# A change to a kernel

A Trainium2 kernel in raw Bass. Each change is traced through the code before it is run; then its result is given, and at the end why.

## The inputs

From the reference program:

~~~python
D_MODEL = 2048
BATCH = 1
SEQ = 256
DEPTH = 1
MLA_HEADS = 8
MLA_Q_RANK = 512
MLA_KV_RANK = 256
MLA_NOPE_DIM = 128
MLA_ROPE_DIM = 64
MLA_V_DIM = 128
MLA_QK_DIM = MLA_NOPE_DIM + MLA_ROPE_DIM
MLA_Q_BLOCK = 128
MOBA_HEADS = 8
MOBA_HEAD_DIM = 128
MOBA_BLOCK = 256
MOBA_TOPK = 3
MOBA_Q_CHUNK = 32
MLA_WIDTH = MLA_HEADS * MLA_V_DIM
MOBA_WIDTH = MOBA_HEADS * MOBA_HEAD_DIM
MIX_WIDTH = MLA_WIDTH + MOBA_WIDTH
IN_SPLITS = (MLA_Q_RANK, MLA_KV_RANK, MLA_ROPE_DIM, MOBA_WIDTH, MOBA_WIDTH, MOBA_WIDTH)
IN_PROJ_DIM = sum(IN_SPLITS)
FFN_DIM = 5632
ROPE_THETA = 10000.0
NORM_EPS = 1e-6
NEG_INF = -1e30
kernel_name = "hymba_mla_moba_macaron_block"
_drawn_inputs = setup_inputs
def setup_inputs(seed: int = 0) -> dict:
    key = jax.random.key(seed)
    ks = jax.random.split(key, 24)
    def w(k, fan_in, fan_out):
        return jax.random.normal(k, (DEPTH, fan_in, fan_out), jnp.float32) * fan_in ** -0.5
    def g(k, n):
        return 1.0 + 0.02 * jax.random.normal(k, (DEPTH, n), jnp.float32)
    return {
        "x": jax.random.normal(ks[0], (BATCH, SEQ, D_MODEL), jnp.float32),
        "ffn1_pre_g": g(ks[1], D_MODEL),
        "ffn1_w_gate": w(ks[2], D_MODEL, FFN_DIM),
        "ffn1_w_up": w(ks[3], D_MODEL, FFN_DIM),
        "ffn1_w_down": w(ks[4], FFN_DIM, D_MODEL),
        "ffn1_post_g": g(ks[5], D_MODEL),
        "mix_pre_g": g(ks[6], D_MODEL),
        "w_in": w(ks[7], D_MODEL, IN_PROJ_DIM),
        "mla_q_norm_g": g(ks[8], MLA_Q_RANK),
        "mla_kv_norm_g": g(ks[9], MLA_KV_RANK),
        "mla_w_uq": w(ks[10], MLA_Q_RANK, MLA_HEADS * MLA_QK_DIM),
        "mla_w_ukv": w(ks[11], MLA_KV_RANK, MLA_HEADS * (MLA_NOPE_DIM + MLA_V_DIM)),
        "mla_out_g": g(ks[12], MLA_WIDTH),
        "moba_out_g": g(ks[13], MOBA_WIDTH),
        "w_out": w(ks[14], MIX_WIDTH, D_MODEL),
        "mix_post_g": g(ks[15], D_MODEL),
        "ffn2_pre_g": g(ks[16], D_MODEL),
        "ffn2_w_gate": w(ks[17], D_MODEL, FFN_DIM),
        "ffn2_w_up": w(ks[18], D_MODEL, FFN_DIM),
        "ffn2_w_down": w(ks[19], FFN_DIM, D_MODEL),
        "ffn2_post_g": g(ks[20], D_MODEL),
    }
def setup_inputs(seed=0):
    import zlib
    import numpy as np
    out = dict(_drawn_inputs(seed))
    spreads = {}
    factors = {'ffn1_pre_g': 3.056,
     'ffn1_post_g': 4.423,
     'mla_q_norm_g': 6.387,
     'mla_kv_norm_g': 4.056,
     'mla_out_g': 22.667,
     'moba_out_g': 21.73,
     'mix_post_g': 10.629,
     'ffn2_pre_g': 19.875,
     'ffn2_post_g': 35.069}
    for name, (base, spread) in spreads.items():
        noise = np.random.default_rng([zlib.crc32(name.encode()), seed]).standard_normal(out[name].shape)
        drawn = base * np.exp(spread * noise) if base else spread * noise
        out[name] = __import__('jax').numpy.asarray(drawn.astype(out[name].dtype))
    for name, factor in factors.items():
        out[name] = (out[name] * factor).astype(out[name].dtype)
    return out
~~~

## The kernel

This version passes the check below. Parts that the changes do not touch are left out, as marked.

~~~python
from collections import namedtuple
from contextlib import ExitStack
import numpy as np
import concourse.bass as bass
from concourse import mybir
P = 128
TILES = 2
TOKENS = P * TILES
D = 2048
DC = D // P
FFN = 5632
FB = 256
N_FB = FFN // FB
FC = FFN // P
HEADS = 8
# ... lines 16 to 19 left out
BANK = 512
# ... lines 21 to 33 left out
IN_BLOCKS, UQ_BLOCKS, UKV_BLOCKS, OUT_BLOCKS = 8, 4, 4, 4
# ... lines 35 to 41 left out
OUT = UKV + UKV_BLOCKS
# ... lines 43 to 48 left out
B_UQ = B_IN + IN_BLOCKS
B_UKV = B_UQ + UQ_BLOCKS
B_OUT = B_UKV + UKV_BLOCKS
# ... lines 52 to 58 left out
T_GU2 = T_UKV + UKV_BLOCKS
# ... lines 60 to 84 left out
O_P3, O_P1, O_P7, O_P6, O_P2, O_P5, O_P4 = range(5, 12)
# ... lines 86 to 88 left out
OP_COUNT = {O_P3: 1, O_P1: 2, O_P7: 3, O_P6: 4, O_P2: 5}
OP_SLOT = {O_P1: 0, O_P3: 1, O_P7: 0, O_P6: 1, O_P5: 0, O_P2: 1, O_P4: 0}
# ... lines 91 to 93 left out
OP_BANK = {O_P1: X_BANK, O_P6: X_BANK, O_P5: X_BANK, O_P3: Y_BANK, O_P2: Y_BANK, O_P7: Z_BANK, O_P4: Z_BANK}
R11, R12, R21, R22 = range(4)
OP_RAW = {O_P1: R11, O_P3: R22, O_P7: R22, O_P6: R11, O_P5: R12, O_P2: R21, O_P4: R21}
def build_layer(nc, x, xT_in, stream, paired, gains, post_gains, rope, out):
    ctx = ExitStack()
    with ctx:
# ... lines 100 to 167 left out
        with ExitStack() as s:
            part0 = sb("part0", [P, TILES, BANK], F32, s)
# ... lines 170 to 179 left out
        rs_rows = part0[:, 0, 0:TOKENS].rearrange("p (t n) -> p t n", t=TILES)
        junk_mix = probs[:, 0, 0:256].bitcast(BF16)
        banks = ctx.enter_context(nc.psum_tensor("banks", [P, 8, BANK], F32))
# ... lines 183 to 195 left out
        piece_used = sem("piece_used")
# ... lines 197 to 205 left out
        taken = sem("taken")
# ... lines 207 to 241 left out
        probs_turned = sem("probs_turned")
# ... lines 243 to 271 left out
        def pair_act(op, a):
            if op in (O_P1, O_P2, O_P4):
                k, t = {O_P1: (0, 0), O_P2: (1, 0), O_P4: (1, 1)}[op]
# ... lines 275 to 296 left out
        def _(sp):
# ... lines 298 to 393 left out
            for n in range(UKV_BLOCKS):
# ... lines 395 to 452 left out
        def _(act):
# ... lines 454 to 456 left out
                    act.wait_ge(piece_used, pc.index - 1)
                nc.scalar.activation(w_hi[:, pc.split, 0:width], raw[:, pc.slot, 0:width], ACT.Copy)\
                  .then_inc(hi_ready, 1)
            def turn_high(turn, k, chunks=range(4)):
                if turn == 0:
                    act.wait_ge(xT_landed[k], 16)
                else:
                    act.wait_ge(quad_turned, 4 * (turn - 1) + k + 1)
                for j in chunks:
                    c = 4 * k + j
                    nc.scalar.activation(act_split(turn, c)[0], turned_chunk(turn, c), ACT.Copy,
                                         scale=gain[:, DC * turn + c:DC * turn + c + 1]).then_inc(act_hi_ready, 1)
            squares = [0]
            def square(of, scratch, tile, col):
                if squares[0]:
                    act.wait_ge(squared, squares[0])
                nc.scalar.activation(scratch, of, ACT.Square, accum_out=sumsq[:, tile, col:col + 1])\
                  .then_inc(squared, 1)
                squares[0] += 1
            def gate(stage, b, parity):
                first, job = (B_GU1, R_PRE1) if stage == GU1 else (B_GU2, R_PRE2)
                if not (isinstance(b, int) and b == 0):
                    act.wait_ge(taken, 2 * first + 2 * b)
                for t in range(TILES):
                    nc.scalar.activation(silu[:, t, :], result(parity, t)[:, 0:FB], ACT.Silu,
                                         scale=rs[:, job, t:t + 1]).then_inc(silu_ready, 1)
            def plain_high(stage, v, k):
                if k == L1 and v.first:
                    free = stage + 7
                elif k == L1:
                    free = used(stage, v.u - 1, L4)
                elif k == L2 and v.first:
                    free = stage + 8
                elif k == L2:
                    free = used(stage, v.u - 1, L5)
                else:
                    free = used(stage, v.u, {L3: L1, L4: L2, L5: L3}[k])
                turn = plain_turn(v, k)
                act.wait_ge(plain_landed[turn], plain_fills(stage, v, k) * 16)
                act.wait_ge(piece_used, free)
                nc.scalar.activation(w_hi[:, turn, :], plain_raw(v, k), ACT.Copy).then_inc(hi_ready, 1)
            def operand_high(stage, v, op):
                if op in (O_P3, O_P1, O_P2):
                    q = OP_RAW[op]
                    act.wait_ge(pair_landed[q], v.u * 16 + 16 * ffn(stage) * (UNITS - 1))
                if op == O_P3 and not v.first:
                    act.wait_ge(piece_used, used(stage, v.u - 1, O_P2))
                elif op == O_P1 and not v.first:
                    act.wait_ge(piece_used, used(stage, v.u - 1, O_P4))
                elif op == O_P7:
                    act.wait_ge(sum_ready, per_unit(stage, v.u, 3, 1))
                    act.wait_ge(op_used, per_unit(stage, v.u, 4, OP_COUNT[O_P1]))
                elif op == O_P6:
                    act.wait_ge(sum_ready, per_unit(stage, v.u, 3, 3))
                    act.wait_ge(op_used, per_unit(stage, v.u, 4, OP_COUNT[O_P3]))
                elif op == O_P5:
                    act.wait_ge(sum_ready, per_unit(stage, v.u, 3, 2))
                    act.wait_ge(op_used, per_unit(stage, v.u, 4, OP_COUNT[O_P7]))
                elif op == O_P2:
                    act.wait_ge(op_used, per_unit(stage, v.u, 4, OP_COUNT[O_P6]))
                elif op == O_P4:
                    act.wait_ge(lo_ready, made(stage, v.u, SUM4))
                    act.wait_ge(piece_used, used(stage, v.u, O_P5))
                nc.scalar.activation(op_hi[:, OP_SLOT[op], :], op_raw(op), ACT.Copy)\
                  .then_inc(hi_ready if op in MADE else op_hi_ready, 1)
            def keep_part(stage, v, to, op):
                if op == O_P1 and not v.first:
                    act.wait_ge(taken, v.u * 4 + 2 * (B_GU1 if stage == GU1 else B_GU2))
                if op in USED:
                    act.wait_ge(piece_used, used(stage, v.u, op))
                else:
                    act.wait_ge(op_used, per_unit(stage, v.u, 4, OP_COUNT[op]))
                nc.scalar.copy(to, banks[:, OP_BANK[op], :]).then_inc(part_kept, 1)
            def gate_mixed(stage, order, part, mixes):
                act.wait_ge(taken, order * 2 + 2 * (B_GU1 if stage == GU1 else B_GU2))
                for t in range(TILES):
                    act.wait_ge(block_mixed, mixes + t)
                    nc.scalar.activation(silu[:, t, :], part[:, t, 0:FB], ACT.Silu).then_inc(silu_ready, 1)
            def unit(stage, v, last=False):
                u = v.u
# ... lines 537 to 545 stand in the diff
                operand_high(stage, v, O_P5)
                keep_part(stage, v, part0[:, 1, :], O_P6)
                operand_high(stage, v, O_P2)
                plain_high(stage, v, L4)
                keep_part(stage, v, part1[:, 0, :], O_P5)
                operand_high(stage, v, O_P4)
                gate_mixed(stage, u * 2, part1, per_unit(stage, u, 4, 1))
                plain_high(stage, v, L5)
                if not last:
                    operand_high(stage, unit_behind(v), O_P3)
                keep_hidden(stage, u * 2 + 1, u * 2)
                if not last:
                    plain_high(stage, unit_behind(v), L1)
                    operand_high(stage, unit_behind(v), O_P1)
            def keep_hidden(stage, b, order):
                first = T_GU1 if stage == GU1 else T_GU2
                act.wait_ge(turned, order + (first + 1))
                nc.scalar.copy(hidT[:, bass.ds(2 * b, 2), :],
                               banks[:, 4, :].rearrange("p (c n) -> p c n", c=2)).then_inc(kept, 1)
            def gate_up(stage, turn):
                if turn == 0:
                    for j in range(4):
                        if j == 0:
                            act.wait_ge(first_landed, 16)
                        elif j == 2:
                            act.wait_ge(raw_landed[0], 16)
                        nc.scalar.activation(w_hi[:, 0, quarter(j)], raw[:, 0, quarter(j)], ACT.Copy)\
                          .then_inc(chunk_hi_ready if j < 3 else hi_ready, 1)
                        if j == 0:
                            act.wait_ge(gains_landed, 16)
                        turn_high(turn, 0, (j,))
                    act.wait_ge(raw_landed[1], 16)
                    for half in range(2):
                        cols = slice(half * PIECE // 2, (half + 1) * PIECE // 2)
                        nc.scalar.activation(w_hi[:, 1, cols], raw[:, 1, cols], ACT.Copy)\
                          .then_inc(hi_ready if half else chunk_hi_ready, 1)
                        if half == 0:
                            turn_high(turn, 1, (0, 1))
                else:
                    turn_high(turn, 0)
                turn_high(turn, 1, range(4) if turn else (2, 3))
                take_high(piece(stage + 2))
                turn_high(turn, 2)
                if turn:
                    take_high(piece(stage + 3))
                turn_high(turn, 3)
                if turn == 0:
                    for t in range(TILES):
                        take_high(piece(stage + 3 + t))
                        act.wait_ge(rows_landed[t], 16)
                        square(rows[:, t, :], junk[:, :], t, 0)
                    take_high(piece(stage + 5))
                else:
                    for t in range(TILES):
                        square(rows[:, t, :], junk[:, :], t, 0)
                    take_high(piece(stage + 4))
                    take_high(piece(stage + 5))
                act.wait_ge(rs_ready, rs_of(R_PRE1 if stage == GU1 else R_PRE2))
                gate(stage, 0, 0)
                take_high(piece(stage + 6))
                take_high(piece(stage + 7))
                keep_hidden(stage, 0, 0)
                act.wait_ge(norm_step, 5 * ffn(stage) + 5)
                act.wait_ge(piece_used, stage + 6)
                nc.scalar.copy(act_hi[:, 0:W_CHUNKS, :].rearrange("p c n -> p (c n)"),
                               normed[:, :, :, :].rearrange("p a o n -> p (a o n)")).then_inc(pair_hi_ready, 1)
                nc.scalar.copy(pair_hi[:, :, :, :], normed_sum[:, :, :, :]).then_inc(pair_hi_ready, 1)
                v = unit_at(0, 0)
                operand_high(stage, v, O_P3)
                operand_high(stage, v, O_P1)
                plain_high(stage, v, L1)
                act.wait_ge(piece_used, stage + 8)
                gate(stage, 1, 1)
                unit(stage, v)
                with act.Fori(0, (UNITS - 3) // 2) as i:
                    unit(stage, unit_at(i, 1))
                    unit(stage, unit_at(i + 1, 0))
                unit(stage, LAST_UNIT, True)
            def take_high_down(pc, n):
                act.wait_ge(raw_landed[pc.slot], 16 * (pc.fills + 1))
# ... lines 626 to 649 left out
            def down(gu_stage, stage):
                take_high_down(piece(stage), 0)
                take_high_down(piece(stage + 1), 1)
                gate_mixed(gu_stage, N_FB - 1, part0, per_unit(gu_stage, UNITS - 1, 4, 3))
# ... lines 654 to 673 left out
            def keep_qk(j):
                act.wait_ge(turned, T_QK + 1 + j)
                for t in range(TILES):
                    ins = nc.scalar.copy(qkT[:, bass.ds(4 * j, 4), tile_of(t)],
                                         banks[:, 4 + t, :].rearrange("p (h n) -> p h n", h=4))
                ins.then_inc(kept, 1)
            def latent_high(first, chunks, bank, g):
                for c in range(chunks):
                    nc.scalar.activation(lat_hi[:, first + c, :],
                                         banks[:, bank + c // 2, (c % 2) * TOKENS:(c % 2 + 1) * TOKENS],
                                         ACT.Copy, scale=gain[:, g + c:g + c + 1]).then_inc(lat_hi_ready, 1)
            def square_latent(tiles_taken, cols, col):
                act.wait_ge(taken, tiles_taken)
                for t in range(TILES):
                    square(lat[:, t, cols], junk_mix[:, 0:cols.stop - cols.start], t, col)
            def keep_q2(j):
                act.wait_ge(turned, T_UQ + j + 1)
                for t in range(TILES):
                    b = banks[:, 4 + t, :].rearrange("p (h n) -> p h n", h=4)
                    nc.scalar.copy(q2T[:, 2 * j:2 * j + 2, tile_of(t)], b[:, 0:2, :])
                    ins = nc.scalar.copy(q2pT[:, j, tile_of(t)], b[:, 2, :])
                ins.then_inc(kept, 1)
            def keep_k2(j):
                act.wait_ge(turned, T_UKV + j + 1)
                for t in range(TILES):
                    b = banks[:, 4 + t, :].rearrange("p (h n) -> p h n", h=4)
                    ins = nc.scalar.copy(k2T[:, 2 * j:2 * j + 2, tile_of(t)], b[:, 0:2, :])
                ins.then_inc(kept, 1)
            def mix_in():
                turn_high(1, 0)
                turn_high(1, 1)
                take_high(piece(IN + 2))
                turn_high(1, 2)
                take_high(piece(IN + 3))
                turn_high(1, 3)
                for t in range(TILES):
                    square(rows[:, t, :], junk[:, :], t, 0)
                take_high(piece(IN + 4), 4 * LAT)
                take_high(piece(IN + 5), 4 * LAT)
                take_high(piece(IN + 6), 4 * LAT)
                take_high(piece(IN + 7), 4 * LAT)
                act.wait_ge(turned, T_CQ + 1)
                latent_high(0, QC, 4, G_Q)
                take_high(piece(IN + 8))
                take_high(piece(IN + 9))
                square_latent(2 * B_IN + 2, slice(0, Q_RANK), 3)
                square_latent(2 * B_IN + 4, slice(Q_RANK, Q_RANK + KV_RANK), 2)
                take_high(piece(IN + 10))
                take_high(piece(IN + 11))
                act.wait_ge(turned, T_CKV + 1)
                latent_high(QC, KVC, 6, G_KV)
                nc.scalar.copy(k2pT[:, :, :], banks[:, 7, :].rearrange("p (v n) -> p v n", v=2)).then_inc(kept, 1)
                with act.Fori(0, 2) as n:
                    for e in range(2):
                        for i in range(4):
                            take_high(piece(IN + 12 + 4 * e + i, n, 8))
                        keep_qk(2 * n + e)
                for i in range(4):
                    take_high(piece(IN + 28 + i))
            def take_high_half(pc, half):
                cols = slice(half * PIECE // 2, (half + 1) * PIECE // 2)
                if half == 0:
                    act.wait_ge(raw_landed[pc.slot], 16 * (pc.fills + 1))
                    act.wait_ge(piece_used, pc.index - 1)
                ins = nc.scalar.activation(w_hi[:, pc.split, cols], raw[:, pc.slot, cols], ACT.Copy)
                if half == 1:
                    ins.then_inc(hi_ready, 1)
            def latent_up():
                uq_width = QC * 2 * (HD + ROPE)
                for j in range(UQ_BLOCKS):
                    take_high(piece(UQ + j), uq_width)
                keep_q2(0)
                take_high(piece(UKV), KVC * BANK)
                keep_q2(1)
                take_high(piece(UKV + 1), KVC * BANK)
                keep_q2(2)
                take_high(piece(UKV + 2), KVC * BANK)
                keep_q2(3)
                take_high(piece(UKV + 3), KVC * BANK)
                keep_k2(0)
# ... lines 754 to 762 stand in the diff
                act.wait_ge(shifted, u + 1)
                if u >= 2:
                    act.wait_ge(probs_turned, u - 1)
                    act.wait_ge(totalled, u - 1)
                nc.scalar.activation(probs[:, a, 0:P], masked[:, a, 0:P], ACT.Exp, bias=shift[:, a, 0:1],
                                     scale=scale, accum_out=total[:, a, 0:1])
                nc.scalar.activation(probs[:, a, P:], masked[:, a, P:], ACT.Exp, bias=shift[:, a, 1:2],
                                     scale=scale, accum_out=total[:, a, 1:2]).then_inc(probs_ready, 1)
            def keep_probs(u):
                a = u % 2
                act.wait_ge(probs_turned, u + 1)
                if u >= 2:
                    act.wait_ge(head_ready, u - 1)
                nc.scalar.copy(probsT[:, a, :], banks[:, 2 + a, 0:3 * P]).then_inc(probs_kept, 1)
            def square_heads(half, t):
                act.wait_ge(head_out, (half + 1) * HEADS)
                square(heads[:, t, half * D // 2:(half + 1) * D // 2], rot_a[:, :].bitcast(BF16), t, half)
            def attention():
                for u in range(2, 2 * HEADS + 2):
                    if u >= 3:
                        keep_probs(u - 2)
                    if u < 2 * HEADS:
                        exponentials(u)
                    if u in (HEADS, HEADS + 1):
                        take_high_half(piece(OUT), u - HEADS)
                    if u in (HEADS + 4, HEADS + 5):
                        take_high_half(piece(OUT + 1), u - HEADS - 4)
                    if u in (HEADS + 2, HEADS + 3):
                        square_heads(0, u - HEADS - 2)
                    if u in (HEADS + 6, HEADS + 7):
                        turn_high(2, 0, ((0, 1), (2, 3))[u - HEADS - 6])
                    if u == HEADS + 9:
                        turn_high(2, 1)
                for t in range(TILES):
                    square_heads(1, t)
            def square_out(n):
                for t in range(TILES):
                    if t == 0:
                        act.wait_ge(tile0_done, FC + n + 1)
                    else:
                        act.wait_ge(piece_used, OUT + 4 * n + 4)
                    square(result(n, t), junk[:, 0:BANK], t, n)
            def mix_out():
                take_high(piece(OUT + 2))
                turn_high(2, 2)
                take_high(piece(OUT + 3))
                turn_high(2, 3)
                for n in range(1, OUT_BLOCKS):
                    take_high(piece(OUT + 4 * n))
                    take_high(piece(OUT + 4 * n + 1))
                    square_out(n - 1)
                    take_high(piece(OUT + 4 * n + 2))
                    take_high(piece(OUT + 4 * n + 3))
                take_high(piece(GU2))
                square_out(OUT_BLOCKS - 1)
                take_high(piece(GU2 + 1))
            act.dma_start(gain[:, :], gains).then_inc(gains_landed, 16)
            gate_up(GU1, 0)
            down(GU1, DOWN1)
            take_high(piece(IN))
            square_down(DOWN1, 1)
            take_high(piece(IN + 1))
            mix_in()
            latent_up()
            attention()
            mix_out()
            gate_up(GU2, 3)
            down(GU2, DOWN2)
            take_high_last(piece(PIECES - 1))
            square_last()
        @block.vector
        def _(dve):
            def take_low(pc, width=PIECE):
                dve.wait_ge(hi_ready, pc.index + 1)
                nc.vector.tensor_tensor(w_lo[:, pc.split, 0:width], raw[:, pc.slot, 0:width],
                                        w_hi[:, pc.split, 0:width], ALU.subtract).then_inc(lo_ready, 1)
            def turn_low(turn, k, chunks=range(4)):
                for j in chunks:
                    c = 4 * k + j
                    if turn == 0 and k == 0:
# ... lines 843 to 848 left out
            def multiply_hidden(stage, b, parity):
# ... lines 850 to 852 left out
                for t in range(TILES):
                    dve.wait_ge(silu_ready, b * 2 + (2 * before + t + 1))
                    nc.vector.scalar_tensor_tensor(
                        out=hid[:, t, :], in0=result(parity, t)[:, FB:], scalar=rs[:, job, t:t + 1],
                        in1=silu[:, t, :], op0=ALU.mult, op1=ALU.mult).then_inc(taken, 1)
# ... lines 858 to 890 left out
            def multiply_mixed(stage, order, part, mixes):
                turns, before = (T_GU1, 0) if stage == GU1 else (T_GU2, N_FB)
                dve.wait_ge(turned, order + turns)
                for t in range(TILES):
                    dve.wait_ge(block_mixed, mixes + t)
                    dve.wait_ge(silu_ready, order * 2 + (2 * before + t + 1))
                    nc.vector.tensor_tensor(hid[:, t, :], part[:, t, FB:], silu[:, t, :], ALU.mult).then_inc(taken, 1)
            def unit(stage, v, last=False):
                u = v.u
                if not v.first:
                    mix_block(stage, u - 1, part0, 0, L5, 4)
                operand_low(stage, v, O_P7)
                if not v.first:
                    multiply_mixed(stage, u * 2 - 1, part0, per_unit(stage, u - 1, 4, 3))
# ... lines 905 to 919 left out
                join_part(part0, 0, banks[:, Y_BANK, :])
# ... lines 921 to 926 left out
                join_part(part0, 1, banks[:, Z_BANK, :])
                if not last:
                    operand_low(stage, unit_behind(v), O_P1)
# ... lines 930 to 1018 left out
            def gate_up(stage):
# ... lines 1020 to 1031 left out
                operand_low(stage, v, O_P1)
# ... lines 1033 to 1054 left out
            def down(gu_stage, stage, sums_before, gain_loads):
                base = DOWN1 if stage == DOWN1 else DOWN2 - FC
                take_low_down(piece(stage), 0, base)
                mix_block(gu_stage, UNITS - 1, part0, 0, L5, 4)
                take_low_down(piece(stage + 1), 1, base)
                multiply_mixed(gu_stage, N_FB - 1, part0, per_unit(gu_stage, UNITS - 1, 4, 3))
# ... lines 1061 to 1098 left out
            def rotate_qk(j, parity):
                dve.wait_ge(piece_used, j * 4 + (IN + 4 * 3))
                dve.wait_ge(turned, T_QK + j)
                for t in range(TILES):
                    if t == 1:
                        dve.wait_ge(taken, j * 2 + (2 * (B_IN + 2) + 1))
# ... lines 1105 to 1107 left out
                    rotate_done(a, b, to, j * 2 + (2 + t + 1)).then_inc(taken, 1)
            def scale_latent(b, width, at):
                dve.wait_ge(piece_used, IN + 4 * (b + 1))
                for t in range(TILES):
                    nc.vector.tensor_scalar(lat[:, t, at:at + width], result(b, t)[:, 0:width],
                                            rs[:, R_PRE_MIX, t:t + 1], None, ALU.mult).then_inc(taken, 1)
# ... lines 1114 to 1122 left out
            def scale_v1(n, parity):
                dve.wait_ge(piece_used, IN + 4 * (7 + n))
                for t in range(TILES):
                    nc.vector.tensor_scalar(v1[:, t, quarter(n)], result(parity, t),
                                            rs[:, R_PRE_MIX, t:t + 1], None, ALU.mult).then_inc(taken, 1)
            def mix_in():
# ... lines 1129 to 1139 left out
                dve.wait_ge(taken, 2 * B_IN + 4)
# ... lines 1141 to 1169 left out
            def split_q2(j):
                dve.wait_ge(piece_used, UQ + j + 1)
                dve.wait_ge(turned, T_UQ + j)
                for t in range(TILES):
                    if t == 1:
                        dve.wait_ge(taken, 2 * (B_UQ + j) + 1)
# ... lines 1176 to 1181 left out
                    rotate_done(a, b, to, 10 + 2 * j + t + 1).then_inc(taken, 1)
            def split_kv2(j):
                dve.wait_ge(turned, T_UKV + j)
                dve.wait_ge(piece_used, UKV + j + 1)
                for t in range(TILES):
# ... lines 1187 to 1189 left out
                    nc.vector.tensor_scalar(v2[:, t, 2 * j * HD:(2 * j + 2) * HD].rearrange("p (h n) -> p h n", h=2),
                                            of[:, :, HD:], rs[:, R_KV, t:t + 1], None, ALU.mult).then_inc(taken, 1)
# ... lines 1192 to 1336 left out
        def _(pe):
# ... lines 1338 to 1356 left out
            def dense_piece(pc, i, blk, parity, width=BANK, n_turn=None):
# ... lines 1358 to 1360 left out
                if i == 0 and not (isinstance(blk, int) and blk in (B_GU1, B_GU1 + 1)):
                    pe.wait_ge(taken, blk * 2 - 2)
# ... lines 1363 to 1392 left out
            def plain_product(stage, v, k):
# ... lines 1394 to 1396 left out
                if k == L1 and v.first:
                    pe.wait_ge(taken, 2 * blocks + 4)
# ... lines 1399 to 1412 left out
            def product(stage, v, op):
# ... lines 1414 to 1422 left out
                elif op == O_P1 and not v.first:
# ... lines 1424 to 1435 left out
                fresh = op in (O_P1, O_P3, O_P2, O_P7)
# ... lines 1437 to 1442 left out
            def unit(stage, v):
                product(stage, v, O_P3)
                product(stage, v, O_P1)
# ... lines 1446 to 1463 left out
            def turn_hidden(stage, b):
# ... lines 1465 to 1467 left out
                pe.wait_ge(taken, b * 2 + (2 * blocks + 2))
# ... lines 1469 to 1549 left out
            def turn_latent(first, chunks, bank, col, count):
                pe.wait_ge(taken, count)
                for c in range(chunks):
                    for t in range(TILES):
                        mm = nc.tensor.transpose(banks[:, bank + c // 2, (c % 2) * TOKENS + t * P:
                                                       (c % 2) * TOKENS + (t + 1) * P],
                                                 lat[:, t, col + c * P:col + (c + 1) * P], ident[:, :])
                return mm
            def turn_qk(j):
                pe.wait_ge(taken, j * 2 + (2 * (B_IN + 2) + 2))
                pe.wait_ge(kept, K_QK + j)
                for t in range(TILES):
                    for h in range(4):
                        mm = nc.tensor.transpose(banks[:, 4 + t, tile_of(h)], turn_in[:, t, tile_of(h)], ident[:, :])
                mm.then_inc(turned, 1)
            def mix_in():
                first_block(IN, B_IN, 1)
                for i in range(4):
                    dense_piece(piece(IN + 4 + i), i, B_IN + 1, 1, LAT)
                    if i == 1:
                        pe.wait_ge(act_ready, 2 * DC)
                        turn_latent(0, QC, 4, 0, 2 * B_IN + 2).then_inc(turned, 1)
                for i in range(4):
                    dense_piece(piece(IN + 8 + i), i, B_IN + 2, 0)
                    if i == 1:
                        turn_latent(QC, KVC, 6, Q_RANK, 2 * B_IN + 4)
                        pe.wait_ge(pe_rows, 2)
                        for v in range(2):
                            for t in range(TILES):
                                at = v * TOKENS + t * P
                                mm = nc.tensor.transpose(banks[:, 7, at:at + P],
                                                         turn_in[:, t, v * ROPE:v * ROPE + P], ident[:, :])
                        mm.then_inc(turned, 1)
                pe.wait_ge(lat_ready, QC)
                with pe.Fori(0, 2) as n:
                    for e in range(2):
                        for i in range(4):
                            dense_piece(piece(IN + 12 + 4 * e + i, n, 8), i, n * 2 + (B_IN + 3 + e), 1 - e)
                            if i == 1:
                                turn_qk(2 * n + e)
                for i in range(4):
                    dense_piece(piece(IN + 28 + i), i, B_IN + 7, 1)
            def latent_block(pc, blk, first, chunks, rhs, width):
                pe.wait_ge(lo_ready, pc.index + 1)
                pe.wait_ge(taken, 2 * blk - 2)
                rhs_hi, rhs_lo = rhs
                for c in range(chunks):
                    for t in range(TILES):
                        mm = three_passes(result(blk, t)[:, 0:width], lat_hi[:, first + c, tile_of(t)],
                                          lat_lo[:, first + c, tile_of(t)], rhs_hi[:, c, :], rhs_lo[:, c, :],
                                          start=(c == 0), stop=(c == chunks - 1))
                return mm
            def turn_q2(j):
                pe.wait_ge(taken, 2 * (B_UQ + j) + 2)
                pe.wait_ge(kept, K_UQ + j)
                for t in range(TILES):
                    for h in range(3):
                        mm = nc.tensor.transpose(banks[:, 4 + t, tile_of(h)], turn_in[:, t, tile_of(h)], ident[:, :])
                mm.then_inc(turned, 1)
            def turn_k2(j):
                pe.wait_ge(taken, 2 * (B_UKV + j) + 2)
                pe.wait_ge(kept, K_UKV + j)
                for t in range(TILES):
                    for h in range(2):
                        mm = nc.tensor.transpose(banks[:, 4 + t, tile_of(h)], turn_in[:, t, tile_of(h)], ident[:, :])
                mm.then_inc(turned, 1)
            def latent_up():
                width = 2 * (HD + ROPE)
                for j in range(UQ_BLOCKS):
                    pc = piece(UQ + j)
                    rhs = [cut(w, pc.split, QC, width) for w in (w_hi, w_lo)]
                    latent_block(pc, B_UQ + j, 0, QC, rhs, width).then_inc(piece_used, 1)
                    if j >= 1:
                        turn_q2(j - 1)
                for j in range(UKV_BLOCKS):
                    pc = piece(UKV + j)
                    rhs = [cut(w, pc.split, KVC, BANK) for w in (w_hi, w_lo)]
                    latent_block(pc, B_UKV + j, QC, KVC, rhs, BANK).then_inc(piece_used, 1)
                    if j == 0:
                        turn_q2(UQ_BLOCKS - 1)
                    else:
                        turn_k2(j - 1)
# ... lines 1632 to 1639 stand in the diff
                    pe.wait_ge(peaked, u - 1)
                h = u % HEADS
                for t, at in ((0, slice(0, P)), (1, slice(P, 3 * P))):
                    keys = slice(0, (t + 1) * P)
                    if u < HEADS:
                        mm = nc.tensor.matmul(s[:, at], qkT[:, h, tile_of(t)], qkT[:, HEADS + h, keys],
                                              start=True, stop=True)
                    else:
                        nc.tensor.matmul(s[:, at], q2T[:, h, tile_of(t)], k2T[:, h, keys], start=True, stop=False)
                        mm = nc.tensor.matmul(s[:, at], q2pT[:, h // 2, tile_of(t)], k2pT[:, h % 2, keys],
                                              start=False, stop=True)
                mm.then_inc(scores_ready, 1)
            def turn_probs(u):
                a = u % 2
                pe.wait_ge(probs_ready, u + 1)
                if u >= 2:
                    pe.wait_ge(probs_kept, u - 1)
                for n in range(3):
                    mm = nc.tensor.transpose(banks[:, 2 + a, tile_of(n)], probs[:, a, tile_of(n)], ident[:, :])
                mm.then_inc(probs_turned, 1)
            def weigh_values(u):
                a, h = u % 2, u % HEADS
                values = v1 if u < HEADS else v2
                cols = slice(h * HD, (h + 1) * HD)
                pe.wait_ge(probs_kept, u + 1)
                if u >= 2:
                    pe.wait_ge(head_out, u - 1)
                nc.tensor.matmul(banks[:, 4 + a, 0:P], probsT[:, a, 0:P], values[:, 0, cols], start=True, stop=True)
                nc.tensor.matmul(banks[:, 4 + a, P:2 * P], probsT[:, a, P:2 * P], values[:, 0, cols],
                                 start=True, stop=False)
                nc.tensor.matmul(banks[:, 4 + a, P:2 * P], probsT[:, a, 2 * P:], values[:, 1, cols],
# ... lines 1671 to 1677 stand in the diff
                    if u < 2 * HEADS + 2:
                        turn_probs(u - 2)
                    weigh_values(u - 3)
                    if u == HEADS + 5:
                        turn(2, 0)
                    if u == HEADS + 8:
                        turn(2, 1)
            def out_piece(pc, i, n, n_turn=None):
                pe.wait_ge(lo_ready, pc.index + 1)
                rhs_hi, rhs_lo = cut(w_hi, pc.split, 4, BANK), cut(w_lo, pc.split, 4, BANK)
                def chunk(j, t):
                    c = 4 * i + j
                    hi, lo = act_split(2, c)
                    return three_passes(result(n, t), hi[:, tile_of(t)], lo[:, tile_of(t)],
                                        rhs_hi[:, j, :], rhs_lo[:, j, :], start=(c == 0), stop=(c == DC - 1))
                if i < 3:
                    for j in range(4):
                        if n_turn is not None:
                            pe.wait_ge(act_ready, DC * n_turn + 4 * i + j + 1)
                        for t in range(TILES):
                            mm = chunk(j, t)
                    mm.then_inc(piece_used, 1)
                else:
                    if n_turn is not None:
                        pe.wait_ge(act_ready, DC * (n_turn + 1))
                    for t in range(TILES):
                        for j in range(4):
                            mm = chunk(j, t)
                        mm.then_inc(piece_used if t else tile0_done, 1)
            def mix_out():
                pe.wait_ge(act_ready, 2 * DC + 4)
                out_piece(piece(OUT), 0, 0)
                turn(2, 2)
                out_piece(piece(OUT + 1), 1, 0, 2)
                turn(2, 3)
                for i in range(2, 4):
                    out_piece(piece(OUT + i), i, 0, 2)
                for n in range(1, OUT_BLOCKS):
                    for i in range(4):
                        if i == 0 and n >= 2:
                            pe.wait_ge(squared, 16 + 2 * (n - 1))
                            pe.wait_ge(y_scaled, 4 + 2 * (n - 1))
                        out_piece(piece(OUT + 4 * n + i), i, n)
            pe.wait_ge(mask_cleared, 1)
            for _ in range(WARM):
                nc.tensor.matmul(banks[:, 5, 0:P], mask[:, 0:P], mask[:, 0:P], start=True, stop=True)
            pe.wait_ge(consts_made, 1)
            gate_up(GU1, 0)
            down(GU1, DOWN1)
            mix_in()
            latent_up()
            attention()
            mix_out()
            gate_up(GU2, 3)
            down(GU2, DOWN2)
def rope_tables():
    parts = []
    for dim in (HD, ROPE):
        inv = (np.float32(1.0) / (np.float32(10000.0) ** (np.arange(0, dim, 2, dtype=np.float32) / np.float32(dim))))
        ang = np.arange(TOKENS, dtype=np.float32)[:, None] * inv.astype(np.float32)[None, :]
        parts += [np.cos(ang), -np.sin(ang), np.sin(ang)]
    return np.concatenate(parts, axis=1).astype(np.float32)
def lay_out_weights(w):
    stream = np.zeros((PIECES, P, PIECE), np.float32)
    paired = np.zeros((8 * (UNITS - 1), P, OPERAND), np.float32)
    def put(first, a):
        groups, cols, chunks, _, width = a.shape
        a = a.transpose(1, 0, 3, 2, 4).reshape(cols * groups, P, chunks * width)
        stream[first:first + cols * groups, :, 0:chunks * width] = a
    def cut_up(m, chunks, width):
        rows, cols = m.shape
        return m.reshape(rows // (chunks * P), chunks, P, cols // width, width).transpose(0, 3, 1, 2, 4)
    for n, gu, dn in ((1, GU1, DOWN1), (2, GU2, DOWN2)):
        gate, up = (cut_up(w[f"ffn{n}_w_{k}"][0], 4, FB) for k in ("gate", "up"))
        both = np.concatenate([gate, up], axis=4)
        put(gu, both[:, 0:2])
        put(dn, cut_up(w[f"ffn{n}_w_down"][0], 2, D // 2))
        blocks = both.transpose(1, 0, 2, 3, 4).reshape(N_FB, DC, P, BANK)
        def side_by_side(parts):
            return np.concatenate(parts, axis=1)
# ... lines 1758 to 1799 left out
~~~

## The check

Each version is built for the chip and then run in the instruction-level simulator with its race detector on. The run must end, and the outputs must be finite and agree with the reference within bounds. A version can fail by a data race, a semaphore race, a deadlock, NaN or inf, wrong values, a read of memory that it has not written, or a refusal by the build. The simulator fills memory that was never written with NaN and refuses most reads of bytes that still belong to an earlier tile.

## Change 1, to the kernel above

~~~diff
--- before.py
+++ after.py
@@ -537,9 +537,9 @@
                 operand_high(stage, v, O_P7)
                 if not v.first:
                     gate_mixed(stage, u * 2 - 1, part0, per_unit(stage, u - 1, 4, 3))
-                keep_part(stage, v, part0[:, 0, :], O_P1)
                 operand_high(stage, v, O_P6)
                 plain_high(stage, v, L2)
+                keep_part(stage, v, part0[:, 0, :], O_P1)
                 plain_high(stage, v, L3)
                 keep_hidden(stage, 1 if v.first else u * 2 - 2, u * 2 - 1)
                 keep_part(stage, v, part1[:, 1, :], O_P7)
@@ -754,9 +754,9 @@
                 keep_k2(1)
                 exponentials(0)
                 keep_k2(2)
-                keep_k2(3)
                 keep_probs(0)
                 exponentials(1)
+                keep_k2(3)
             def exponentials(u):
                 a = u % 2
                 scale = MOBA_SCALE if u < HEADS else MLA_SCALE
@@ -1632,8 +1632,8 @@
                     if j >= 2:
                         scores(j - 2)
                 scores(2)
+                turn_probs(0)
                 turn_k2(UKV_BLOCKS - 1)
-                turn_probs(0)
             def scores(u):
                 s = banks[:, 6 + u % 2, :]
                 if u >= 2:
@@ -1671,7 +1671,7 @@
                                  start=False, stop=True).then_inc(head_ready, 1)
             def attention():
                 for u in range(3, 2 * HEADS + 3):
-                    if u == HEADS:
+                    if u == 3:
                         pe.wait_ge(kept, K_GU2)
                     if u < 2 * HEADS:
                         scores(u)
~~~

### Trace

1. Hunks in order.
 - ACT `unit`: `keep_part(... part0[:, 0, :], O_P1)` moves behind `operand_high(O_P6)` and `plain_high(L2)`. It touches `X_BANK`, `part0`, `part_kept`.
 - ACT `latent_up`: `keep_k2(3)` moves behind `keep_probs(0)` and `exponentials(1)`. It touches banks 4, 5 and 2, `k2T`, `probsT`, `kept`.
 - PE `latent_up`: `turn_probs(0)` (bank 2) moves ahead of `turn_k2(3)` (banks 4, 5).
 - PE `attention`: `pe.wait_ge(kept, K_GU2)` moves from u = 8 to u = 3.

2. Unit hunk, counts. The copy stays the first `part_kept` increment of the unit, since O_P6 and L2 increment only `hi_ready` or `op_hi_ready`. The order of those increments (P7, P6, L2, L3) is unchanged, so no threshold shifts.

3. Unit hunk, deadlock. Could O_P6 or L2 need the copy? O_P6 waits `sum_ready` 3 and `op_used` for O_P3, the unit's first product. L2 waits `stage + 8` or the previous unit's L5. PE reaches O_P3 before O_P1. The DVE lines that make the sums are left out, so whether one follows `join_part(part0, 0, ...)` is not shown; the printed lines give no cycle. The copy still carries its `op_used`/`piece_used` wait, and its earlier `taken` wait remains ahead on ACT.

4. Kept chain. `turn_k2(3)` waits `kept >= K_UKV + 3`, given by `keep_k2(2)`, which stays ahead of the moved block. `keep_k2(3)` waits `turned >= T_UKV + 4`, given by `turn_k2(3)`. `turn_probs(0)` needs `exponentials(0)`, on ACT before `keep_k2(2)`. `exponentials(1)` needs scores(1), issued at j = 3. No cycle appears.

5. Banks 4 and 5 after the move. `weigh_values(0)` at u = 3 writes bank 4. Formerly `probs_kept >= 1` implied `keep_k2(3)`, because that copy preceded `keep_probs(0)` on ACT. Now it does not. The wait on `kept` at u = 3 replaces it, ahead of `scores(3)`, `turn_probs(1)` and `weigh_values(0)`. ACT reaches `keep_k2(3)` without needing anything from u = 3. `k2T` is first read at u = 8, also covered.

6. Bank 2 before the move. What did `turn_k2(3)` do for `turn_probs(0)`? It waited `taken >= 2 * (B_UKV + 3) + 2`, so both tiles of the last UKV block had been consumed by DVE. After the swap, `turn_probs(0)` waits only `probs_ready >= 1`, and writes `banks[:, 2, ...]`.

7. Where does that last block live? `mix_in` turns into banks 4 to 7 while results accumulate, so the result banks appear to be 0 to 3. Block `B_IN + 7` has parity 1. `latent_block` waits `2 * blk - 2`, two blocks back, so B_UQ must use the other parity, 0. UQ_BLOCKS is 4, so B_UKV is even in effect and `B_UKV + 3` has parity 1. With the natural pairing 2 * parity + t, its tile 0 is bank 2. The `result` definition is left out; the pairing is inferred.

8. Does the new path imply that DVE finished `split_kv2(3)`? `probs_ready` 1 comes from `exponentials(0)`, which waits `shifted >= 1`, a DVE increment for scores(0). Scores(0) are issued at j = 2, before latent block 3. `split_kv2(3)` waits `piece_used` for block 3 and `turned >= T_UKV + 3`, both later on PE. If DVE handles softmax step 0 before split 3, nothing orders bank 2's read against the transpose. PE's `scores(2)`, which waits `peaked >= 1`, stood ahead of `turn_k2(3)`, and ACT put `exponentials(0)` ahead of `keep_k2(2)`; both placements fit a DVE queue with step 0 first. The DVE sequence itself is left out.

9. Consequence under that order: DVE reads bank 2 in `split_kv2(3)` while PE transposes into it. The Trainium skill's PSUM page says two engines on one bank and quadrant at once collide, and that the chip does not arbitrate. The removed protection is the `taken` wait; the diff adds no counterpart for bank 2.

10. Weighing. Banks 4 and 5 are covered by the moved `kept` wait, and no deadlock shows. The exposed place is bank 2 at `turn_probs(0)`, dependent on the unseen bank pairing and DVE order, both pointed to by the printed lines. The forecast is a data race there, with real room for a pass if DVE's shift for step 0 follows split 3.

Verdict before the run: it fails with a data race (chance of passing: 42 in 100).

### Result

The version failed with a data race.

~~~text
PsumBankConflict: PSUM bank conflict (core 0): DVE READ(banks) and the earlier PE WRITE(banks) both use PSUM bank 2, partitions 0-31, and nothing orders them: the earlier instruction is PE instruction #4225 and engine DVE is only synchronized with PE instructions through #4218.
Prior Instruction I-7494 :  PE Matmult out=[dt.float32@banks_set+1280:[[4096, 128], [1, 128]]] in=[dt.float32@ident_set:[[128, 128], [1, 128]], dt.float32@probs_set+256:[[768, 128], [1, 128]]] start_tensor_calc=True stop_tensor_calc=True is_transpose=True tile_size=(128, 128) tile_position=(0, 0)  update:S[probs_turned]++1
Current Instruction I-3924 : DVE TensorScalarPtr wait:S[piece_used]>=172 out=[dt.float32@turn_in_set:[[1024, 128], [1, 256]]] in=[dt.float32@banks_set+1024:[[4096, 128], [256, 2], [1, 128]], dt.float32@rs_set+8:[[20, 128], [1, 1]]] op0=AluOpType.mult reverse0=False op1=AluOpType.bypass reverse1=False apply_transpose=False is_tensor_scalar_addr=False is_scalar_tensor_tensor=False is_tensor_tensor_scan=False negate_second_output=False 
~~~

## Trying a fix

Steps 6 to 9 found this fault: PE's I-7494 is the third transpose of `turn_probs(0)`, DVE's I-3924 likely `split_kv2(3)` on tile 0, both in bank 2. The repair must restore the `taken` wait before `turn_probs(0)`; waiting there keeps the swapped order.

~~~diff
--- before.py
+++ after.py
@@ -1633,4 +1633,5 @@
                         scores(j - 2)
                 scores(2)
+                pe.wait_ge(taken, 2 * (B_UKV + UKV_BLOCKS - 1) + 2)
                 turn_probs(0)
                 turn_k2(UKV_BLOCKS - 1)
~~~

The threshold is the one `turn_k2(3)` already uses, so both tiles are read before bank 2 is overwritten. No cycle should arise: before the change, `keep_probs(0)` and `exponentials(1)` already followed `turn_k2(3)`, so DVE could not need them before `split_kv2(3)`. Bank 4 keeps its `kept` wait. The remaining risk is a left-out reader that used `probs_turned` as proof of `turn_k2(3)`, or the moved copy in `unit`; a pass is likely. Chance of passing: 87 in 100.

The patched version passed the check.

The run confirms the cure on the simulator; the patched version was not run on a chip. The patch orders more than bank 2 needs: "The repair must restore the `taken` wait" is too strong, as by the printed increments tile 0's `2 * (B_UKV + 3) + 1` suffices. It gives up overlap of `turn_probs(0)` with DVE's tile 1 and keeps every moved line. "likely `split_kv2(3)`" rests partly on left-out lines, but `turn_k2(2)`, ahead of `turn_probs(0)` on PE, already waits for block 2's reads, which leaves only block 3. No run tested the `unit` hunk alone.

## Why change 1 failed

The Trainium skill's PSUM page has engines kept apart by bank and quadrant, not by address. In the passing kernel the first line of `turn_k2(3)`, a wait on `taken`, ordered the later transposes on PE too.

A chip is exposed as well: by that page such a collision is not arbitrated, raises an error and mostly gives wrong reads, and a late read would find turned probabilities. Chip behaviour is not run.

The trace in hindsight. Steps 6 to 9 decided it. Step 7 inferred the bank pairing, since `result` is left out; the message bears out tile 0 in bank 2. Step 8 left open whether DVE handles softmax step 0 before split 3; the message, with the transpose as the earlier instruction, bears out that order. The order of step 3's left-out DVE lines stays unseen, but the patched version keeps the unit hunk and passed. No second fault was named.

To carry over. When a block is moved ahead of another on the same engine, list the waits inside the block it overtakes and check which memory of the moved block they guarded, including result banks reused for a new purpose.
